# Hybrid layer: GLA, S5 and RG-LRU branches, output projection, MLP

A Trainium2 kernel in Tile, and a series of changes to it. Each change is traced through the code, then its result is given.

The kernel normalises 1024 tokens of width 1024, keeps them transposed as high and low F32R parts in `hhi` and `hlo`, and forms each projection as matmuls of high and low parts accumulated in PSUM. The generators `inproj`, `outproj` and `mlp` make up the filler `body`; the S5, RG, GLA and scale tasks sit on a heap ordered by the estimated clock `clk[0]`, and the set `done` gates what is emitted when. Most SBUF tiles have tag "s", `[P, 1024]` in fp32, and share 46 slots. PE and SP keep code order, the prologue keeps it on Activation, DVE and Pool as well, and semaphores derived from tile accesses order the engines. `outproj` adds four phases of two row blocks each, as listed in `PH`, into eight `X` tiles, and `mlp` adds its result to the same tiles.

## The inputs

The reference program's inputs, by name, type and shape:

~~~text
x: float32 [1, 1024, 1024]
attn_norm: float32 [1, 1024]
w_in: float32 [1, 1024, 2320]
gla_w_gk_up: float32 [1, 16, 256]
gla_b_gk: float32 [1, 256]
gla_norm: float32 [1, 128]
s5_lambda_re: float32 [1, 16, 64]
s5_lambda_im: float32 [1, 16, 64]
s5_log_dt: float32 [1, 16]
s5_b_re: float32 [1, 16, 64, 16]
s5_b_im: float32 [1, 16, 64, 16]
s5_c_re: float32 [1, 16, 16, 64]
s5_c_im: float32 [1, 16, 16, 64]
s5_d: float32 [1, 256]
s5_w_glu: float32 [1, 256, 256]
s5_b_glu: float32 [1, 256]
s5_norm: float32 [1, 256]
rg_conv_w: float32 [1, 4, 256]
rg_conv_b: float32 [1, 256]
rg_w_a: float32 [1, 4, 64, 64]
rg_b_a: float32 [1, 256]
rg_w_x: float32 [1, 4, 64, 64]
rg_b_x: float32 [1, 256]
rg_lambda: float32 [1, 256]
rg_norm: float32 [1, 256]
w_out: float32 [1, 1024, 1024]
mlp_norm: float32 [1, 1024]
w_up: float32 [1, 1024, 5632]
mlp_conv_w: float32 [1, 3, 2816]
mlp_conv_b: float32 [1, 2816]
w_down: float32 [1, 2816, 1024]
final_norm: float32 [1024]
~~~

## The kernel

This version passes the check below. Parts that the changes do not touch are left out, as marked.

~~~python
import heapq
import math
from contextlib import ExitStack
import concourse.bass as bass
import concourse.tile as tile
from concourse import mybir
from concourse.masks import make_identity
from concourse._compat import with_exitstack
F32 = mybir.dt.float32
F32R = mybir.dt.float32r
I32 = mybir.dt.int32
AF = mybir.ActivationFunctionType
ALU = mybir.AluOpType
PSUM = bass.MemoryType.PSUM
MUL, ADD, SUB, MAX, MIN = ALU.mult, ALU.add, ALU.subtract, ALU.max, ALU.min
P = 128
D = 1024
T = 1024
NK = D // P
DFF = 2816
NF = DFF // P
EPS = 1e-6
Q0, K0, V0, G0, GK0, S0, RX0, RG0 = 0, 256, 512, 1024, 1536, 1552, 1808, 2064
MAGIC = 12582912.0
NSLOT = 46
GFF = 2
NSC = 3
TBL = 0.4
XLAG = 2
PREP = 2
XN = 0.65
LAT = 1.0
GLAD = 1.5
GLAD2 = 2.0
POLL = 0.3
DLY = {}
@with_exitstack
def tile_hybrid_layer(
    ctx: ExitStack,
    tc: tile.TileContext,
    x, attn_norm, w_in, gla_w_gk_up, gla_b_gk, gla_norm,
    s5_lambda_re, s5_lambda_im, s5_log_dt, s5_b_re, s5_b_im, s5_c_re, s5_c_im,
# ... lines 43 to 46 left out
):
    nc = tc.nc
    G = nc.gpsimd
    dump = dump or (lambda name, ap: None)
    mark = mark or (lambda task: None)
    (attn_norm, w_in, gla_w_gk_up, gla_b_gk, gla_norm, s5_lambda_re, s5_lambda_im, s5_log_dt,
     s5_b_re, s5_b_im, s5_c_re, s5_c_im, s5_d, s5_w_glu, s5_b_glu, s5_norm, rg_conv_w, rg_conv_b,
# ... lines 54 to 62 left out
    def f32(ap):
        return ap.bitcast(F32)
    const = ctx.enter_context(tc.tile_pool(name="const", bufs=1))
    slots = ctx.enter_context(tc.tile_pool(name="slots", bufs=NSLOT))
    dram = ctx.enter_context(tc.tile_pool(name="dram", bufs=1, space=bass.MemoryType.DRAM))
    psA = ctx.enter_context(tc.tile_pool(name="psA", bufs=2, space=PSUM))
    scr_u = dram.tile([256, 8, P], F32, tag="scr_u", name="scr_u")
    scr_k = dram.tile([2, 2, 16, 8, 512], F32, tag="scr_k", name="scr_k")
    scr_y = dram.tile([256, 8, P], F32, tag="scr_y", name="scr_y")
    def fxt(shape, name, dt=F32, bufs=1):
        return const.tile(list(shape), dt, tag=name, name=name, bufs=bufs)
    ct = fxt
    def st(shape=(P, 1024), name="st", dt=F32):
        return slots.tile(list(shape), dt, tag="s", name=name)
    class Carve:
        def __init__(self, name):
            self.t, self.o, self.n = None, 1024, name
        def __call__(self, shape, dt=F32):
# ... lines 81 to 86 left out
            self.o += n
            if dt is not F32:
                ap = ap.bitcast(dt)
            if len(shape) > 2:
# ... lines 91 to 96 left out
    class Eng:
        def __init__(self, eng, key, fix, per):
            self.e, self.k, self.f, self.p = eng, key, fix, per
        def __getattr__(self, name):
            fn = getattr(self.e, name)
            def call(*a, **k):
                if name != "dma_start":
                    n = 1
                    for d in a[0].shape[1:]:
                        n *= d
                    c = self.f + n * self.p
                    busy[self.k] = max(busy[self.k], clk[0]) + c
                    tnow[0] = max(tnow[0] + c, busy[self.k]) + 0.15
                return fn(*a, **k)
            return call
    V = Eng(nc.vector, "V", 0.07, 1.04e-3)
    A = Eng(nc.scalar, "A", 0.2, 0.84e-3)
    def mm(ps, lhsT, rhs, start=True, stop=True):
        n = 1
        for d in rhs.shape[1:]:
            n *= d
        clk[0] += max(n, 256) / 2400.0 if rhs.dtype == F32R else max(n * 4, 512) / 2400.0
        nc.tensor.matmul(ps, lhsT, rhs, start=start, stop=stop)
    def tp(ps, src, idn=None):
        clk[0] += 0.11
        nc.tensor.transpose(ps, src, ident if idn is None else idn)
    heap, seq = [], [0]
    def push(t, task):
        heapq.heappush(heap, (t, seq[0], task))
        seq[0] += 1
    def spawn(gen, delay, name):
        push(clk[0] + DLY.get((name, 0), delay), [gen, name, 0])
    def run(filler):
        while True:
            if heap and heap[0][0] <= clk[0]:
                _, _, task = heapq.heappop(heap)
                tnow[0] = clk[0]
# ... lines 134 to 139 left out
                else:
                    task[2] += 1
                    d = max(d, tnow[0] - clk[0] + LAT)
                    push(clk[0] + DLY.get((task[1], task[2]), d), task)
            elif filler is not None and (mark(None), next(filler, None))[1]:
                pass
            elif heap:
                clk[0] = max(clk[0], heap[0][0])
            else:
                return
    def pm(name="pm"):
        return psA.tile([P, 512], F32, tag="mm", name=name, bufs=2)
    def sm(name="sm"):
        return psA.tile([P, 512], F32, tag="sm", name=name, bufs=2)
    def gm(name="gm"):
        return psA.tile([P, 512], F32, tag="gm", name=name, bufs=4)
    HS = [slice(0, 512), slice(512, 1024)]
    def load(ap):
        raw = st(name="raw")
        nc.sync.dma_start(raw.rearrange("p (k c) -> p k c", c=ap.shape[2]) if len(ap.shape) == 3 else raw, ap)
        return raw
    def split_raw(raw):
        hi, lo = st(name="whi", dt=F32R), st(name="wlo", dt=F32R)
        A.copy(hi, raw)
        V.tensor_tensor(lo, raw, f32(hi), op=SUB)
        return hi, lo
    def cols(src, c0, n=P, r0=0, r1=D):
        return src[r0:r1, c0:c0 + n].rearrange("(k p) c -> p k c", p=P)
    def by_k(hl):
        return tuple(a.rearrange("p (k c) -> p k c", c=P) for a in hl)
    def split_cols(src, c0):
        return by_k(split_raw(load(cols(src, c0))))
    def split_rows(src, k):
        return split_raw(load(src[k * P:(k + 1) * P, :]))
    wq = {}
    wraw = {}
    BASE = {"s": S0, "rx": RX0, "rg": RG0, "q": Q0, "k": K0, "g": G0}
    def fetch_raw(key):
        if key in wraw:
            return
        kind, i = key
        if kind == "v":
            wraw[key] = [load(cols(w_in, V0 + i * 256, 256, kk * 512, kk * 512 + 512)) for kk in range(2)]
        elif kind == "gk":
            raw = ct([P, NK, 16], "rawgk")
            nc.sync.dma_start(raw, cols(w_in, GK0, 16))
            wraw[key] = raw
        else:
            wraw[key] = load(cols(w_in, BASE[kind] + i * P))
    def fetch(key):
        if key in wq:
            return
        fetch_raw(key)
        raw = wraw[key]
        if key[0] == "v":
            wq[key] = [split_raw(r) for r in raw]
        elif key[0] == "gk":
            gh = ct([P, NK, 32], "gh", F32R)
            A.copy(gh[:, :, 0:16], raw)
            V.tensor_tensor(gh[:, :, 16:32], raw, f32(gh[:, :, 0:16]), op=SUB)
            wq[key] = gh
        else:
            wq[key] = by_k(split_raw(raw))
    order = [("s", 0), ("s", 1), ("q", 0), ("k", 0), ("gk", 0), ("v", 0), ("g", 0), ("g", 1), ("rx", 0), ("rx", 1),
             ("rg", 0), ("rg", 1), ("q", 1), ("k", 1), ("v", 1), ("g", 2), ("g", 3)]
    ident = ct([P, P], "ident")
    make_identity(nc, ident)
    ones = ct([P, P], "ones")
    V.memset(ones, 1.0)
    mhalf = ct([P, 32], "mhalf")
    V.memset(mhalf, -0.5)
    with tc.manual_schedule(engines={mybir.EngineType.SP}):
        xts = []
        cv0 = Carve("rows")
        R1, R2, R0, R3 = cv0([P, P]), cv0([P, P]), cv0([P, P]), cv0([P, P])
        for R in (R0, R3, R1, R2):
            V.memset(R, 0.0)
        def rows(t, r, src, n, w=P):
            nc.sync.dma_start(t[r:r + n, 0:w], src)
        ldt = cv0([P, 2])
        cv = Carve("s5p")
        nats = [cv([P, 2, 64]) for _ in range(4)]
        br, bi = cv([P, 8, 16]), cv([P, 8, 16])
        def s5_rows():
            nc.sync.dma_start(ldt[32:40, :], s5_log_dt.rearrange("(a b) -> a b", b=2))
            rows(R3, 0, s5_lambda_re.rearrange("(a b) p -> a (b p)", b=2), 8)
            rows(R3, 8, s5_lambda_im.rearrange("(a b) p -> a (b p)", b=2), 8)
            rows(R3, 16, rg_lambda.rearrange("(k p) -> k p", p=P), 2)
        for tt in range(8):
            xts.append(st(name="xt"))
            nc.sync.dma_start(xts[tt], xin[tt * P:(tt + 1) * P, :])
            if tt == 0:
                rows(R0, 0, attn_norm.rearrange("(k p) -> k p", p=P), 8)
            if tt in (3, 5):
                fetch_raw(order[(tt - 3) // 2])
            if tt == 3:
                s5_rows()
        for i, s_d in enumerate((s5_c_re, s5_c_im)):
            for g8 in range(2):
                nc.sync.dma_start(nats[i * 2 + g8][:, 0, :], s_d[g8 * 8:(g8 + 1) * 8].rearrange("g h p -> (g h) p"))
        for t_, s_d in ((br, s5_b_re), (bi, s5_b_im)):
            nc.sync.dma_start(t_, s_d.rearrange("(a b) p h -> (b p) a h", b=2))
        fetch_raw(order[2])
        fetch_raw(order[3])
        rows(R1, 8, mlp_norm.rearrange("(k p) -> k p", p=P), 8)
        rows(R1, 16, gla_b_gk.rearrange("(k p) -> k p", p=P), 2)
# ... lines 246 to 262 left out
    def stat_op(src, junk, n):
        ss = fxt([P, 1], "ss1", bufs=8)
        A.activation(junk, src, AF.Square, accum_out=ss)
        V.tensor_scalar(ss, ss, 1.0 / n, EPS, MUL, ADD)
        G.tensor_tensor(ss, ss, mhalf[:, 0:1], op=ALU.pow)
        return ss
    def norm_T(src_tiles, gain, h_, l_, k):
        n = len(src_tiles) * P
        ps = gm("pT")
        for j, s in enumerate(src_tiles):
            tp(ps[:, j * P:(j + 1) * P], s[:, k * P:(k + 1) * P])
        A.activation(h_, ps[:, :n], AF.Copy, scale=gain[:, k:k + 1])
        V.scalar_tensor_tensor(l_, ps[:, :n], gain[:, k:k + 1], f32(h_), MUL, SUB)
    done = set()
    def x_stats(hf):
        for tt in range(hf * 4, hf * 4 + 4):
            xt = xts[tt]
            ss = stat_op(xt, st(name="junk"), D)
            V.tensor_scalar(xt, xt, ss, None, MUL)
    def x_norm(hf):
        for k in range(NK):
            norm_T(xts[hf * 4:hf * 4 + 4], c_an, hhi[k][:, HS[hf]], hlo[k][:, HS[hf]], k)
            if k >= XLAG:
                done.add(("h", hf, k - XLAG))
            yield -3
        for k in range(NK - XLAG, NK):
            done.add(("h", hf, k))
            yield -3
    c_mn = pc1[:, 8:16]
# ... lines 292 to 309 left out
    DT = {}
    def n8(w=8):
        return cv([P, w])
    def vts(a, s1, s2, o0, o1=None, o=None, w=8):
        o = n8(w) if o is None else o
        if o1 is None:
            V.tensor_scalar(o, a, s1, None, o0)
        else:
            V.tensor_scalar(o, a, s1, s2, o0, o1)
        return o
    def vtt(a, b, op, o=None, w=8):
        o = n8(w) if o is None else o
        V.tensor_tensor(o, a, b, op=op)
        return o
    def vst(a, s, b, o0, o1, o=None, w=8):
        o = n8(w) if o is None else o
        V.scalar_tensor_tensor(o, a, s, b, o0, o1)
        return o
# ... lines 328 to 340 left out
    def exp_full(a, w=8):
        p, s = exp_parts(a, w)
        return vst(p, 1.0, s, ADD, MUL, w=w)
    sp2, sp4 = spc[:, 0:2], spc[:, 2:4]
    def params_s5():
        V.tensor_copy(R3[32:40, :].rearrange("a (b p) -> a b p", b=2),
                      ldt[32:40, :].unsqueeze(2).to_broadcast([8, 2, 64]))
        ps = sm("psR")
        tp(ps[:, 0:40], R3[0:40, :], ident[0:40, 0:40])
        V.tensor_copy(pc3, ps[:, 0:40])
        ein = n8(10)
        V.tensor_copy(ein[:, 0:8], c_ldt)
        nl = vts(c_lam, -1.0, None, MUL, w=2)
        na = vtt(nl, c_lam, MAX, w=2)
        na = vts(na, -1.0, None, MUL, o=na, w=2)
        V.tensor_copy(ein[:, 8:10], na)
        eo = exp_full(ein, w=10)
        DT["dt"], ee = eo[:, 0:8], eo[:, 8:10]
        e2 = vts(ee, 2.0, None, ADD, w=2)
        V.reciprocal(e2, e2)
        sq_ = vtt(ee, e2, MUL, w=2)
        z2 = vtt(sq_, sq_, MUL, w=2)
        pp = vts(z2, 2.0 / 17, None, MUL, w=2)
        for i in (15, 13, 11, 9, 7, 5, 3):
            pp = vst(pp, 2.0 / i, z2, ADD, MUL, o=pp, w=2)
        pp = vst(pp, 2.0, sq_, ADD, MUL, o=pp, w=2)
        sp = vts(nl, 0.0, None, MAX, w=2)
        sp = vtt(sp, pp, ADD, o=sp, w=2)
        vts(sp, 2.0, None, MUL, o=sp2, w=2)
        vts(sp, -4.0, None, MUL, o=sp4, w=2)
    Cr, Ci = cv([P, 8, 16]), cv([P, 8, 16])
    def c_transpose():
        for i, t_ in enumerate((Cr, Ci)):
            for g8 in range(2):
                nat = nats[i * 2 + g8]
                G.tensor_copy(nat[:, 1, :], nat[:, 0, :])
                ps = sm("psC")
                tp(ps[:, :P], nat.rearrange("a b p -> a (b p)"))
                pv = ps[:, :P].rearrange("q (a b h) -> q a b h", b=2, h=16)
                A.mul(t_[0:64, g8 * 4:(g8 + 1) * 4, :], pv[0:64, :, 0, :], 1.0 - 2.0 * i)
                A.mul(t_[64:128, g8 * 4:(g8 + 1) * 4, :], pv[64:128, :, 1, :], 1.0 - 2.0 * i)
        done.add("C")
        return
        yield
    def params():
        for R, pc in ((R1, pc1), (R2, pc2)):
            ps = sm("psR")
            tp(ps[:, :P], R)
            V.tensor_copy(pc, ps[:, :P])
        V.tensor_scalar(hv[:, 0:2], c_ba, 0.5, None, MUL)
        V.tensor_scalar(hv[:, 2:4], c_bx, 0.5, None, MUL)
        V.tensor_scalar(hv[:, 4:6], c_bglu, 0.5, None, MUL)
        V.tensor_scalar(hv[:, 6:8], c_sn, 0.5, None, MUL)
        V.tensor_scalar(hv[:, 8:9], c_gn, 0.5, None, MUL)
        done.add("params")
        return
        yield
    S5 = {}
    def s5_tables():
        dt = DT["dt"]
        aa = vtt(c_lre, dt, MUL)
        p_, s_ = exp_parts(aa)
        ea = vst(p_, 1.0, s_, ADD, MUL)
        em1 = vtt(p_, s_, MUL, o=p_)
        yield -2
        em1 = vst(s_, -1.0, em1, ADD, ADD, o=em1)
        th = vtt(c_lim, dt, MUL)
        nn = vts(th, 1.0 / (2 * math.pi), MAGIC, MUL, ADD)
        nn = vts(nn, -MAGIC, None, ADD, o=nn)
        yield -2
# ... lines 411 to 447 left out
        def cmul(o_re, o_im, a_re, a_im, b_re, b_im, tmps, eng=V):
            u1, u2 = tmps
            eng.tensor_tensor(u1, a_im, b_im, op=MUL)
            eng.tensor_tensor(u2, a_re, b_im, op=MUL)
            eng.tensor_tensor(o_re, a_re, b_re, op=MUL)
            eng.tensor_tensor(o_im, a_im, b_re, op=MUL)
            eng.tensor_tensor(o_re, o_re, u1, op=SUB)
            eng.tensor_tensor(o_im, o_im, u2, op=ADD)
        pt = [cv([P, 8, 4]) for i in range(4)]
        yield -2
        def bc(ap, n):
            return ap.unsqueeze(2).to_broadcast([P, 8, n])
        m = 1
        while m < 8:
            cmul(pw[:, 0, :, m + 1:2 * m + 1], pw[:, 1, :, m + 1:2 * m + 1],
                 pw[:, 0, :, 1:m + 1], pw[:, 1, :, 1:m + 1],
# ... lines 464 to 487 left out
        yield -2
        while m < P:
            mr, mi = n8(), n8()
            cmul(mr, mi, cosT[:, :, m - 1], sinT[:, :, m - 1], ur, ui, (pt[2][:, :, 0], pt[3][:, :, 0]))
# ... lines 492 to 499 left out
        yield 0.0
        while "C" not in done:
            yield -1
        def outer(o_re, o_im, a_re, a_im, pre, pim, t1, t2):
            cmul(o_re, o_im, a_re, a_im, pre, pim, (t1, t2))
# ... lines 505 to 511 left out
        def bj(ap):
            return ap.unsqueeze(2).to_broadcast(sh4)
        yield -2
        def bh(ap):
            return ap.unsqueeze(3).to_broadcast(sh4)
# ... lines 517 to 543 left out
        for q2 in range(2):
            Kp = st((P, 240, 4), "Kp")
            G.memset(Kp[0:32, 0:112, :], 0.0)
            for q in range(2):
                ps = sm("psK")
                pv = ps.rearrange("a (g n) -> a g n", n=256)
                for i in range(2):
                    gp = q2 * 4 + q * 2 + i
                    lr = Bdr[:, gp].rearrange("a b h -> a (b h)")
                    li = Bdi[:, gp].rearrange("a b h -> a (b h)")
                    mm(pv[0:32, i, 0:16], lr, Cr[:, gp, :], start=True, stop=False)
                    mm(pv[0:32, i, 0:16], li, Ci[:, gp, :], start=False, stop=True)
                    er = Er[:, gp, 0:7, :].rearrange("a d h -> a (d h)")
                    ei = Ei[:, gp, 0:7, :].rearrange("a d h -> a (d h)")
                    mm(pv[0:32, i, 16:128], lr, er, start=True, stop=False)
                    mm(pv[0:32, i, 16:128], li, ei, start=False, stop=True)
                A.copy(Kp[0:32, 112:240, q * 2:q * 2 + 2].rearrange("p n a -> p a n"), pv[0:32, :, 0:128])
            kd = Kp[0:32, 112:128, :].rearrange("p n a -> p a n")
            V.tensor_tensor(kd, kd, dg[:, q2 * 4:q2 * 4 + 4], op=ADD)
            k0 = Kp[0:32, 112:240, :]
            win = bass.AP(k0.tensor, k0.offset, [list(k0.ap[0]), [-64, 8], [1, 512]])
            nc.sync.dma_start(scr_k[q2].rearrange("b h j n -> (b h) j n"), win)
            Mt.append(st((P, 2, 512), f"Mt{q2}"))
# ... lines 567 to 589 left out
        dump("cosT", cosT[:, 0, :])
        S5.update(done=True, Mt=Mt, WTr=WTr, WTi=WTi, Ez=Ez, cosT=cosT, sinT=sinT, rho=rho)
    rgs, GL, osb = {}, {}, {}
    ut, U, vts_ = {}, {}, {}
    yrg, ys5 = [], []
    def evac(kind, i, hf, ps):
        sl = HS[hf]
        if kind == "s":
            if i not in ut:
                ut[i] = st((P, 8, P), "ut")
            A.copy(ut[i][:, :, hf * 64:(hf + 1) * 64], ps.rearrange("p (c j) -> p j c", j=8))
            if hf == 1:
                nc.sync.dma_start(scr_u[i * P:(i + 1) * P], ut[i])
                U[i] = st((P, 8, P), f"U{i}")
                nc.sync.dma_start(U[i], scr_u[i * P:(i + 1) * P].rearrange("(g h) j c -> (h j) g c", h=16))
        elif kind == "rx":
            if hf == 0:
                rgs["xb", i] = fxt([P, 3 + T], "xb", bufs=2)
                rgs["xc", i] = st(name="xc")
                V.memset(rgs["xb", i][:, 0:3], 0.0)
            A.copy(rgs["xb", i][:, 3 + hf * 512:3 + (hf + 1) * 512], ps)
            A.activation(rgs["xc", i][:, sl], ps, AF.Identity, bias=c_cb[:, i:i + 1], scale=c_cw[:, 6 + i:7 + i])
            if hf == 1:
                spawn(rg_task(i), 0.0, f"rg{i}")
        elif kind == "rg":
            if hf == 0:
                rgs["gl", i] = st(name="gl")
            A.activation(rgs["gl", i][:, sl], ps, AF.Gelu_apprx_tanh)
        elif kind in "qk":
            if hf == 0:
                GL[kind, i] = st(name=kind + "s")
            A.copy(GL[kind, i][:, sl], ps)
            if kind == "q" and hf == 0:
                spawn(gla_gate(i), 0.5, f"gate{i}")
            if kind == "k" and hf == 1:
                spawn(gla_task(i), 0.0, f"gla{i}")
        elif kind == "g":
            if hf == 0:
                GL["sg", i] = st(name="sg")
            sg = GL["sg", i][:, sl]
            A.activation(sg, ps, AF.Tanh, scale=0.5)
            V.scalar_tensor_tensor(sg, sg, 1.0, ps, ADD, MUL)
    def inproj():
        steps = [(order[i], hf) for hf in range(2) for i in range(3)]
        steps += [(key, hf) for key in order[3:] for hf in range(2)]
        for key, hf in steps:
            if key[0] in ("rx", "rg"):
                while "params" not in done:
                    yield False
            if hf == 0:
                o = order.index(key)
                for a in range(o, min(o + (2 if o else 1), len(order))):
                    fetch(order[a])
                for a in range(o + 2, min(o + 3, len(order))):
                    fetch_raw(order[a])
            kind, i = key
            if kind == "v":
                vts_[i, hf] = st((P, 4, 256), f"v{i}")
                for tt in range(hf * 4, hf * 4 + 4):
                    ps = pm("pv")
                    sl = slice(tt * P, (tt + 1) * P)
                    for k in range(NK):
                        wh, wl = (a[:, (k % 4) * 256:(k % 4 + 1) * 256] for a in wq[key][k // 4])
                        mm(ps[:, :256], hhi[k][:, sl], wh, k == 0, False)
                        mm(ps[:, :256], hhi[k][:, sl], wl, False, False)
                        mm(ps[:, :256], hlo[k][:, sl], wh, False, k == NK - 1)
                        if k % 2:
                            yield True
                    A.copy(vts_[i, hf][:, tt % 4, :], ps[:, :256])
            elif kind == "gk":
                ps = pm("pgk")
                if hf == 0:
                    GL["gkl"] = st(name="gkl")
                    G.memset(GL["gkl"], 0.0)
                for k in range(NK):
                    mm(ps[0:32, :], wq[key][:, k, :], hhi[k][:, HS[hf]], k == 0, False)
                    mm(ps[0:32, :], wq[key][:, k, :], hlo[k][:, HS[hf]], False, k == NK - 1)
                    yield True
                A.copy(GL["gkl"][0:32, HS[hf]], ps[0:32, :])
                if hf == 1:
                    gla_setup()
            else:
                hi, lo = wq[key]
                ps = pm("pj")
                for k in range(NK):
                    while ("h", hf, k) not in done:
                        yield False
                    mm(ps, hi[:, k, :], hhi[k][:, HS[hf]], k == 0, False)
                    mm(ps, hi[:, k, :], hlo[k][:, HS[hf]], False, False)
                    mm(ps, lo[:, k, :], hhi[k][:, HS[hf]], False, k == NK - 1)
                    yield True
                evac(kind, i, hf, ps)
            if hf == 1:
                done.add(key)
    rst = {}
    def rs_rows(name, src, n):
        t_ = ct([P, P], "rst_" + name)
        G.memset(t_, 0.0)
        ps = sm("psT")
        tp(ps[0:n, 0:P], src)
        A.copy(t_[0:n, :], ps[0:n, 0:P])
        rst[name] = t_
    def rs_bcast(name, idx):
        ps = sm("psB")
        for j, r in enumerate(idx):
            mm(ps[:, j * P:(j + 1) * P], ident[:, r:r + 1].to_broadcast([P, P]), rst[name])
        return ps
    gsc = {}
    def group_scale(name, ys, scale, keys):
        while any(key not in done for key in keys):
            yield -1
        rs = gsc[name] = ct([P, 8], "rs_" + name)
        sqs = []
        for c2 in range(2):
# ... lines 704 to 708 left out
        for q in range(2):
            ps = sm("psq")
            for i in range(4):
                t0 = (q * 4 + i) * P
                mm(ps[:, i * P:(i + 1) * P], sqs[0][:, t0:t0 + P], ones)
            V.tensor_scalar(rs[:, q * 4:(q + 1) * 4], ps.rearrange("p (i c) -> p i c", c=P)[:, :, 0],
                            scale, EPS, MUL, ADD)
        G.tensor_tensor(rs, rs, mhalf[:, 0:8], op=ALU.pow)
        done.add(("rs", name))
    def rg_weights():
        cv2 = Carve("smw")
        rgw = cv2([P, 2, 2, P])
        rgs["wg"] = wg = cv2([P, 2, 256])
        G.memset(rgw, 0.0)
        for gi, wsrc in enumerate((rg_w_a, rg_w_x)):
            for h2 in range(2):
                hs = slice(h2 * 64, (h2 + 1) * 64)
                nc.sync.dma_start(rgw[hs, :, gi, hs], wsrc.rearrange("(c h) i j -> h i c j", h=2)[h2])
        nc.sync.dma_start(wg, s5_w_glu.rearrange("(k p) c -> p k c", p=P))
        rgs["w"] = rgw
    def rg_task(c2):
# ... lines 730 to 751 left out
        V.tensor_tensor_scan(xc, nw, ti, 0.0, MUL, ADD)
        while ("rg", c2) not in done:
            yield -1
        V.tensor_tensor(xc, xc, rgs["gl", c2], op=MUL)
        yrg.append(xc)
        done.add(("rgy", c2))
    y2 = {}
    def s5_half(q):
        while not (S5.get("done") and ("s", q) in done):
            yield -1
        yield 0.0
# ... lines 763 to 784 left out
        S_ = st((P, 2, 4, P), "Sq")
# ... lines 786 to 797 left out
        for b in range(2):
            ps = sm("psY")
            for i in range(4):
# ... lines 801 to 803 left out
                for ri in range(2):
                    mm(pg, Ez[ri * 2 + q][:, g // 2, g % 2, :], S_[:, ri, g // 2, :], False, ri == 1 and i == 3)
            A.activation(yg[:, b * 4:(b + 1) * 4, :], ps.rearrange("p (i c) -> p i c", c=P), AF.Gelu_apprx_tanh)
            yield 0.3
        nc.sync.dma_start(scr_y[q * P:(q + 1) * P].rearrange("(g h) t c -> (h t) g c", h=16), yg)
        y2[q] = st((P, 8, P), f"y2{q}")
        nc.sync.dma_start(y2[q], scr_y[q * P:(q + 1) * P])
        done.add(("y2", q))
    def s5_glu():
        while not (("y2", 0) in done and ("y2", 1) in done):
            yield -1
        yield 8.0
        wg = rgs["wg"]
        for c2 in range(2):
# ... lines 818 to 827 left out
            V.scalar_tensor_tensor(ys5[c2].rearrange("p (c t) -> p t c", t=8), tg, 1.0, y2[c2], ADD, MUL)
        done.add("s5y")
    def gla_setup():
        wgk = fxt([P, 256], "wgk")
# ... lines 832 to 845 left out
    def gla_gate(p):
        while ("gk", 0) not in done or "params" not in done:
            yield -1
        gkl, wgk = GL["gkl"], GL["wgk"]
# ... lines 850 to 905 left out
    def gla_task(p):
        while ("b", p) not in GL or (p == 1 and ("gla", 0) not in done):
            yield -1
        mk, scb = GL["mk"], GL["scb"]
        rsg = ct([P, 8, 2], f"rsg{p}")
        S_prev = None
        while ("v", p) not in done:
            yield -1
        nxt = gla_prep(p, 0)
        for hf in range(2):
# ... lines 916 to 924 left out
            for i in range(4):
# ... lines 926 to 952 left out
                for h2 in range(2):
                    mm(pov[:, h2, cl], vt[:, h2 * P:(h2 + 1) * P], sc[:, h2, :], i % 2 == 0 and h2 == 0,
                       i % 2 == 1 and h2 == 1 and S_in is None)
                if S_in is not None:
                    mm(pov[:, :, cl], S_in, hb[:, i].rearrange("p a c -> p (a c)"), False, i % 2 == 1)
                if i % 2 == 1:
# ... lines 959 to 961 left out
                    spawn(gla_norm(p, hf, b8, rsg, sq), 2.0, f"gn{p}{hf}{i}")
                if hf == 0 and i == PREP:
                    nxt = gla_prep(p, 1)
                yield GLAD2
        done.add(("gla", p))
    def gla_norm(p, hf, b8, rsg, sq):
        pq = sm("pq")
# ... lines 969 to 971 left out
        V.tensor_scalar(rsg[:, b8 - 1:b8 + 1, :], pq.rearrange("p (a b c) -> p a b c", a=2, b=2)[:, :, :, 0],
                        1.0 / P, EPS, MUL, ADD)
        if b8 % 4 != 3:
            return
        r_ = rsg[:, hf * 4:hf * 4 + 4, :]
        G.tensor_tensor(r_, r_, mhalf[:, 0:8].rearrange("p (a b) -> p a b", a=4), op=ALU.pow)
        yield 5.0
        nm = f"g{p}{hf}"
        rs_rows(nm, r_.rearrange("p a b -> p (a b)"), 8)
        yield 3.0
        ot = osb[p, hf]
        for h2 in range(2):
            ps = rs_bcast(nm, [i * 2 + h2 for i in range(4)])
            V.tensor_tensor(ot[:, h2, :], ot[:, h2, :], ps, op=MUL)
        for h2 in range(2):
            while ("g", p * 2 + h2) not in done:
                yield -1
            V.tensor_tensor(ot[:, h2, :], ot[:, h2, :], GL["sg", p * 2 + h2][:, HS[hf]], op=MUL)
        done.add(("o", p, hf))
    yh, yl, wo, X = {}, {}, {}, []
    def split(src, gain, hi, lo):
        A.activation(hi, src, AF.Copy, scale=gain)
        V.scalar_tensor_tensor(lo, src, gain, f32(hi), MUL, SUB)
    def split_y(k, srcs, gn):
        yh[k], yl[k] = st(name=f"yh{k}", dt=F32R), st(name=f"yl{k}", dt=F32R)
        n = T // len(srcs)
        for i, src in enumerate(srcs):
            split(src, gn, yh[k][:, i * n:(i + 1) * n], yl[k][:, i * n:(i + 1) * n])
    def prep_out(ph):
        k0, need = PH[ph]
        while any(key not in done for key in need):
            yield -1
        for k in (k0, k0 + 1):
            wo[k] = split_rows(w_out, k)
            if ph == 0:
                split_y(k, [yrg[k - 6]], c_rn[:, k - 6:k - 5])
            elif ph == 1:
                split_y(k, [ys5[k - 4]], hv[:, 6 + k - 4:7 + k - 4])
            else:
                split_y(k, [osb[k // 2, hf][:, k % 2, :] for hf in range(2)], hv[:, 8:9])
        if ph == 0:
            for tt in range(8):
                X.append(st(name=f"X{tt}"))
                nc.sync.dma_start(X[tt], xin[tt * P:(tt + 1) * P, :])
        done.add(("split", ph))
        if ph < 3:
            spawn(prep_out(ph + 1), 0.0, f"prep{ph + 1}")
    PH = [(6, [("rgy", 0), ("rgy", 1), ("g", 3)]), (4, ["s5y"]), (0, [("o", 0, 0), ("o", 0, 1)]),
          (2, [("o", 1, 0), ("o", 1, 1)])]
    def outproj():
        spawn(prep_out(0), 0.0, "prep0")
        for ph in range(4):
            while ("split", ph) not in done or (ph < 2 and ("rs", "rs"[ph]) not in done):
                yield False
            k0 = PH[ph][0]
            for tt in range(8):
                sl = slice(tt * P, (tt + 1) * P)
                for cf in range(2):
                    ps = pm("po2")
                    for j, k in enumerate((k0, k0 + 1)):
                        whi, wlo = wo[k]
                        mm(ps, yh[k][:, sl], whi[:, HS[cf]], j == 0, False)
                        mm(ps, yh[k][:, sl], wlo[:, HS[cf]], False, False)
                        mm(ps, yl[k][:, sl], whi[:, HS[cf]], False, j == 1)
                        yield True
                    xs_ = X[tt][:, HS[cf]]
                    if ph < 2:
                        V.scalar_tensor_tensor(xs_, ps, gsc["rs"[ph]][:, tt:tt + 1], xs_, MUL, ADD)
                    else:
                        V.tensor_tensor(xs_, xs_, ps, op=ADD)
                if ph == 3:
                    xn = st(name="xn")
                    ss = stat_op(X[tt], xn, D)
                    V.tensor_scalar(xn, X[tt], ss, None, MUL)
                    xns.append(xn)
                    if tt % 4 == 3:
                        spawn(h2_norm(tt // 4), 3.0, f"h2n{tt // 4}")
    gh2, gl2, xns = {}, {}, []
    def h2_norm(hf):
        if hf == 1:
            ff_fetch(0)
        for k in range(0, NK, 2):
            hi, lo = st((P, 2, 512), "h2hi", F32R), st((P, 2, 512), "h2lo", F32R)
            for i in range(2):
                gh2[hf, k + i], gl2[hf, k + i] = hi[:, i, :], lo[:, i, :]
        for k in range(NK):
            norm_T(xns[hf * 4:hf * 4 + 4], c_mn, gh2[hf, k], gl2[hf, k], k)
            yield 0.6
        done.add(("h2", hf))
    pdn = [0]
    def pd():
        pdn[0] += 1
        return pm("pd") if pdn[0] % 2 else sm("pd")
    FW, FB = {}, {}
    def ff_fetch(f):
        if f < NF and f not in FW:
            FW[f] = split_cols(w_up, f * P) + split_cols(w_up, DFF + f * P)
    def ff(f, hf):
        sl = HS[hf]
        o0 = hf * 512
        while ("h2", hf) not in done:
            yield False
        if hf == 0:
# ... lines 1075 to 1083 left out
        for i, nm in enumerate(("pu", "pg")):
            ps = gm(nm)
            hi, lo = w[2 * i], w[2 * i + 1]
            for k in range(NK):
                mm(ps, hi[:, k, :], gh2[hf, k], k == 0, False)
                mm(ps, hi[:, k, :], gl2[hf, k], False, False)
                mm(ps, lo[:, k, :], gh2[hf, k], False, k == NK - 1)
                yield True
            pss.append(ps)
            if i == 0:
# ... lines 1094 to 1101 left out
    def down(fs, fnb=None):
        for tt in range(8):
            sl = slice(tt * P, (tt + 1) * P)
            for cf in range(2):
                ps = pd()
                for j, f in enumerate(fs):
# ... lines 1108 to 1110 left out
                    mm(ps, al[:, sl], dh[:, HS[cf]], False, j == len(fs) - 1)
                    yield True
                xs_ = X[tt][:, HS[cf]]
                V.tensor_tensor(xs_, xs_, ps, op=ADD)
            if fnb is not None:
                xo = st(name="xo")
                ss = stat_op(X[tt], xo, D)
                V.scalar_tensor_tensor(xo, X[tt], ss, fnb, MUL, MUL)
                nc.sync.dma_start(yout[tt * P:(tt + 1) * P, :], xo)
    def mlp():
        groups = [list(range(g, min(g + GFF, NF))) for g in range(0, NF, GFF)]
        prev = None
        for g_ in groups:
            if prev is None:
                steps = [(f, hf) for hf in range(2) for f in g_]
            else:
                steps = [(f, hf) for f in g_ for hf in range(2)]
            for f, hf in steps:
                yield from ff(f, hf)
            if prev is not None:
                yield from down(prev)
            prev = g_
        fnb = st(name="fnb")
        nc.sync.dma_start(fnb, final_norm.unsqueeze(0).to_broadcast([P, D]))
        yield from down(prev, fnb)
    def whole():
        yield from inproj()
        yield from outproj()
        yield from mlp()
    ET = mybir.EngineType
    with tc.manual_schedule(engines={ET.PE, ET.SP}):
        body = whole()
        with tc.manual_schedule(engines={ET.Activation, ET.DVE, ET.Pool}):
            ps = sm("psR")
            tp(ps[:, 0:8], R0[0:8, :], ident[0:8, 0:8])
            V.tensor_copy(c_an, ps[:, 0:8])
            x_stats(0)
            fetch(order[0])
            for k, _ in enumerate(x_norm(0)):
                if k >= XLAG:
                    next(body)
            fetch(order[1])
            x_stats(1)
            params_s5()
        clk[0] = 17.0
        spawn(s5_tables(), 3.0, "tab")
        spawn(c_transpose(), 8.0, "ctr")
        rg_weights()
        spawn(x_norm(1), 3.0, "xn1")
        spawn(params(), 10.0, "params")
        spawn(s5_half(0), 20.0, "s50")
        spawn(s5_half(1), 20.0, "s51")
        spawn(s5_glu(), 20.0, "glu")
        spawn(group_scale("r", yrg, 1.0 / 256, [("rgy", 0), ("rgy", 1)]), 20.0, "gsr")
        spawn(group_scale("s", ys5, 0.25 / 256, ["s5y"]), 20.0, "gss")
        run(body)
_INS = ['x', 'attn_norm', 'w_in', 'gla_w_gk_up', 'gla_b_gk', 'gla_norm', 's5_lambda_re', 's5_lambda_im',
        's5_log_dt', 's5_b_re', 's5_b_im', 's5_c_re', 's5_c_im', 's5_d', 's5_w_glu', 's5_b_glu', 's5_norm',
        'rg_conv_w', 'rg_conv_b', 'rg_w_a', 'rg_b_a', 'rg_w_x', 'rg_b_x', 'rg_lambda', 'rg_norm', 'w_out',
        'mlp_norm', 'w_up', 'mlp_conv_w', 'mlp_conv_b', 'w_down', 'final_norm']
_OUTS = [((1, 1024, 1024), 'float32')]
def kernel(**inputs):
    import numpy as _np
    import concourse.bacc as _bacc
    import concourse.tile as _tile
    from concourse import mybir as _mybir
    from concourse.bass_utils import run_bass_kernel_spmd as _run
    nc = _bacc.Bacc("TRN2", target_bir_lowering=False, num_devices=1)
    arrays, args = {}, []
    for name in _INS:
        a = _np.ascontiguousarray(inputs[name])
        arrays[f"in_{name}_dram"] = a
        args.append(nc.dram_tensor(f"in_{name}_dram", a.shape, _mybir.dt.from_np(a.dtype), kind="ExternalInput").ap())
    for i, (shape, dtype) in enumerate(_OUTS):
        dt = _mybir.dt.from_np(_np.dtype(dtype))
        args.append(nc.dram_tensor(f"out_{i}_dram", shape, dt, kind="ExternalOutput").ap())
    with _tile.TileContext(nc) as tc:
        tile_hybrid_layer(tc, *args)
    r = _run(nc, [arrays], core_ids=[0])
    return r.results[0]["out_0_dram"]
TCKW = dict(schedule_with_timeline_sim=True)
~~~

## The check

Each version is built for the chip and then run in the instruction-level simulator with its race detector on. The run must end, and the outputs must be finite and agree with the reference within bounds. A version can fail by a data race (a PSUM bank conflict among them), a semaphore race, a deadlock, NaN or inf, wrong values, a read of memory that it has not written, or a refusal by the build. The simulator fills memory that was never written with NaN and refuses most reads of bytes that still belong to an earlier tile. Tile gives a tile its slot at its first write; tiles of one tag take their slots in the order in which the code first writes them, while other ready work may be reordered; a deadlock over slots is found when the kernel is built.

## Change 1, to the kernel above

This one passes the check and is taken as given; some later changes start from it.

~~~diff
--- before.py
+++ after.py
@@ -200,8 +200,8 @@
             wq[key] = gh
         else:
             wq[key] = by_k(split_raw(raw))
-    order = [("s", 0), ("s", 1), ("q", 0), ("k", 0), ("gk", 0), ("v", 0), ("g", 0), ("g", 1), ("rx", 0), ("rx", 1),
-             ("rg", 0), ("rg", 1), ("q", 1), ("k", 1), ("v", 1), ("g", 2), ("g", 3)]
+    order = [("s", 0), ("s", 1), ("q", 0), ("k", 0), ("gk", 0), ("v", 0), ("g", 0), ("g", 1), ("q", 1), ("k", 1),
+             ("v", 1), ("rx", 0), ("rx", 1), ("rg", 0), ("rg", 1), ("g", 2), ("g", 3)]
     ident = ct([P, P], "ident")
     make_identity(nc, ident)
     ones = ct([P, P], "ones")
@@ -373,7 +373,6 @@
         for i, t_ in enumerate((Cr, Ci)):
             for g8 in range(2):
                 nat = nats[i * 2 + g8]
-                G.tensor_copy(nat[:, 1, :], nat[:, 0, :])
                 ps = sm("psC")
                 tp(ps[:, :P], nat.rearrange("a b p -> a (b p)"))
                 pv = ps[:, :P].rearrange("q (a b h) -> q a b h", b=2, h=16)
@@ -1003,9 +1002,9 @@
             yield -1
         for k in (k0, k0 + 1):
             wo[k] = split_rows(w_out, k)
-            if ph == 0:
+            if k0 == 6:
                 split_y(k, [yrg[k - 6]], c_rn[:, k - 6:k - 5])
-            elif ph == 1:
+            elif k0 == 4:
                 split_y(k, [ys5[k - 4]], hv[:, 6 + k - 4:7 + k - 4])
             else:
                 split_y(k, [osb[k // 2, hf][:, k % 2, :] for hf in range(2)], hv[:, 8:9])
@@ -1016,14 +1015,15 @@
         done.add(("split", ph))
         if ph < 3:
             spawn(prep_out(ph + 1), 0.0, f"prep{ph + 1}")
-    PH = [(6, [("rgy", 0), ("rgy", 1), ("g", 3)]), (4, ["s5y"]), (0, [("o", 0, 0), ("o", 0, 1)]),
+    PH = [(4, ["s5y", ("g", 3)]), (0, [("o", 0, 0), ("o", 0, 1)]), (6, [("rgy", 0), ("rgy", 1)]),
           (2, [("o", 1, 0), ("o", 1, 1)])]
+    GS = {4: "s", 6: "r"}
     def outproj():
         spawn(prep_out(0), 0.0, "prep0")
         for ph in range(4):
-            while ("split", ph) not in done or (ph < 2 and ("rs", "rs"[ph]) not in done):
+            k0 = PH[ph][0]
+            while ("split", ph) not in done or (k0 in GS and ("rs", GS[k0]) not in done):
                 yield False
-            k0 = PH[ph][0]
             for tt in range(8):
                 sl = slice(tt * P, (tt + 1) * P)
                 for cf in range(2):
@@ -1035,8 +1035,8 @@
                         mm(ps, yl[k][:, sl], whi[:, HS[cf]], False, j == 1)
                         yield True
                     xs_ = X[tt][:, HS[cf]]
-                    if ph < 2:
-                        V.scalar_tensor_tensor(xs_, ps, gsc["rs"[ph]][:, tt:tt + 1], xs_, MUL, ADD)
+                    if k0 in GS:
+                        V.scalar_tensor_tensor(xs_, ps, gsc[GS[k0]][:, tt:tt + 1], xs_, MUL, ADD)
                     else:
                         V.tensor_tensor(xs_, xs_, ps, op=ADD)
                 if ph == 3:
@@ -1149,9 +1149,13 @@
             for k, _ in enumerate(x_norm(0)):
                 if k >= XLAG:
                     next(body)
-            fetch(order[1])
+                if k == 5:
+                    fetch(order[1])
             x_stats(1)
+            fetch(order[2])
             params_s5()
+            for nat in nats:
+                G.tensor_copy(nat[:, 1, :], nat[:, 0, :])
         clk[0] = 17.0
         spawn(s5_tables(), 3.0, "tab")
         spawn(c_transpose(), 8.0, "ctr")
@@ -1184,7 +1188,7 @@
     for i, (shape, dtype) in enumerate(_OUTS):
         dt = _mybir.dt.from_np(_np.dtype(dtype))
         args.append(nc.dram_tensor(f"out_{i}_dram", shape, dt, kind="ExternalOutput").ap())
-    with _tile.TileContext(nc) as tc:
+    with _tile.TileContext(nc, schedule_with_timeline_sim=True) as tc:
         tile_hybrid_layer(tc, *args)
     r = _run(nc, [arrays], core_ids=[0])
     return r.results[0]["out_0_dram"]
~~~

## Change 2, to the kernel above

~~~diff
--- before.py
+++ after.py
@@ -373,7 +373,6 @@
         for i, t_ in enumerate((Cr, Ci)):
             for g8 in range(2):
                 nat = nats[i * 2 + g8]
-                G.tensor_copy(nat[:, 1, :], nat[:, 0, :])
                 ps = sm("psC")
                 tp(ps[:, :P], nat.rearrange("a b p -> a (b p)"))
                 pv = ps[:, :P].rearrange("q (a b h) -> q a b h", b=2, h=16)
~~~

The change removes the Pool copy of `nat[:, 0, :]` into `nat[:, 1, :]` from `c_transpose`, leaving the transposes and the scaled copies into `Cr` and `Ci` as they were. Two things are to be checked: whether both halves of each `nat` are written before `tp` reads them, and whether partitions 64 to 127 of `pv` hold the C values that `A.mul` takes.

Each entry of `nats` is `cv([P, 2, 64])`. The DMA in the prologue writes `nats[i * 2 + g8][:, 0, :]`, half 0 on all 128 partitions. The line taken out was the writer of half 1. `tp` is handed `nat.rearrange("a b p -> a (b p)")`, 128 columns of which 64 to 127 are half 1. So half of the columns that `tp` reads were never written, and the simulator holds NaN there.

The Trainium skill's page "TensorE: Matmul & The Clock Gate" gives the PE transpose as `out = in.T @ identity`, so output partition q is made from input column q. Partitions 0 to 63 of `ps` come from half 0, and the first `A.mul`, on `pv[0:64, :, 0, :]`, takes finite C values.

Partitions 64 to 127 come from half 1, and every element there is NaN. The second `A.mul` reads `pv[64:128, :, 1, :]`, 64 partitions of 4 times 16 values, and all of them are NaN. This happens in the first pass, at `i` 0 and `g8` 0, so the `A.mul` for odd groups of `Cr` reads NaN.

Verdict: it produces NaN or inf.

Result: the version produced NaN or inf.

~~~text
NonfiniteError: psC_468 has 4096 nan elements, 100%
~~~

## Change 3, on top of change 1

~~~diff
--- before.py
+++ after.py
@@ -373,6 +373,7 @@
         for i, t_ in enumerate((Cr, Ci)):
             for g8 in range(2):
                 nat = nats[i * 2 + g8]
+                G.tensor_copy(nat[:, 1, :], nat[:, 0, :])
                 ps = sm("psC")
                 tp(ps[:, :P], nat.rearrange("a b p -> a (b p)"))
                 pv = ps[:, :P].rearrange("q (a b h) -> q a b h", b=2, h=16)
@@ -629,10 +630,10 @@
             A.activation(sg, ps, AF.Tanh, scale=0.5)
             V.scalar_tensor_tensor(sg, sg, 1.0, ps, ADD, MUL)
     def inproj():
-        steps = [(order[i], hf) for hf in range(2) for i in range(3)]
-        steps += [(key, hf) for key in order[3:] for hf in range(2)]
+        steps = [(order[0], 0), (order[1], 0), (order[0], 1), (order[1], 1)]
+        steps += [(key, hf) for key in order[2:] for hf in range(2)]
         for key, hf in steps:
-            if key[0] in ("rx", "rg"):
+            if key[0] != "s":
                 while "params" not in done:
                     yield False
             if hf == 0:
~~~

The change adds a `nat` copy back to `c_transpose` beside the prologue one, runs both halves of the two "s" keys first in `inproj`, and makes every other key wait for "params". Two things are to be checked: whether `params()` can finish while `inproj` yields False, and whether the resulting order of first writes lets every tile of tag "s" get a slot.

`params()` tests nothing in `done`, and its `return` stands before its only `yield`, so its first turn runs it through `done.add("params")`. It is spawned at `clk[0] = 17.0` with delay 10.0 and an empty `DLY`, hence at 27.0. When the filler yields False, `run` sets `clk[0] = max(clk[0], heap[0][0])`, so the task gets its turn without `inproj`; the ("h", 1, k) keys that (`order[0]`, 1) now needs sooner come from `x_norm(1)` on the heap in the same way. The prologue emits the matmuls of the first "s" step, and after 17.0 three "s" steps still precede ("q", 0), each of 24 matmuls costing at least 512/2400, or 5.12. The clock then stands at 32.36 or more, and the gate is already open.

In the version it starts from, the step (`order[2]`, 0) wrote `whi` and `wlo` of ("k", 0) and then `qs` before `U[0]` and `U[1]`. Now these three follow `U[1]`, while the one raw tile of ("k", 0) is held longer. At `U[0]` and `U[1]` two fewer slots are held, and once `qs` is written the held tiles are the same kinds. Keys from `order[3]` on keep their sequence.

The extra `nat` copy rewrites half 1 with the same half 0 before `tp`, so the values stand.

Verdict: it passes the check.

Result: the version passed the check.

## Change 4, on top of change 1

~~~diff
--- before.py
+++ after.py
@@ -1035,8 +1035,8 @@
                         mm(ps, yl[k][:, sl], whi[:, HS[cf]], False, j == 1)
                         yield True
                     xs_ = X[tt][:, HS[cf]]
-                    if k0 in GS:
-                        V.scalar_tensor_tensor(xs_, ps, gsc[GS[k0]][:, tt:tt + 1], xs_, MUL, ADD)
+                    if ph < 2:
+                        V.scalar_tensor_tensor(xs_, ps, gsc["rs"[ph]][:, tt:tt + 1], xs_, MUL, ADD)
                     else:
                         V.tensor_tensor(xs_, xs_, ps, op=ADD)
                 if ph == 3:
~~~

The change makes the accumulation into `X` in `outproj` choose its scale by `ph` and `"rs"[ph]` instead of by `k0` and `GS`. Two things are to be checked: whether `gsc["rs"[ph]]` is the scale of the branch whose rows `PH[ph]` selects, and whether the wait at the head of each phase covers the `gsc` entry that the phase reads.

In the version it starts from, `PH` gives `k0` the values 4, 0, 6, 2, and `prep_out` fills `yh` and `yl` from `ys5` for 4 and 5, from `yrg` for 6 and 7, and from `osb` for 0 to 3. `"rs"[0]` is "r" and `"rs"[1]` is "s". Phase 0 therefore scales the S5 product by `gsc["r"]`, a statistic of `yrg`. Phase 1 scales GLA rows by `gsc["s"]`, although `gla_norm` has already multiplied `ot` by its own factors. Phase 2, the RG rows, falls to `V.tensor_tensor(xs_, xs_, ps, op=ADD)` and gets no scale. Only phase 3 is right.

The wait still goes by `GS[k0]`: phase 0 tests ("rs", "s"), phase 1 tests no scale, phase 2 tests ("rs", "r"). Phase 1's `gsc["s"]` was covered one phase earlier, but phase 0 reads `gsc["r"]` untested.

That is a second fault. Phase 0 waits for ("g", 3), which `order` puts after the "rx" and "rg" keys, so `gsc["r"]` is likely finished by then, and a finished `gsc["r"]` is still the per-token factor of another branch. Three of four phases add wrong terms to `X`, which `stat_op`, the MLP and `yout` take over: finite, wrong outputs.

Verdict: it gives wrong values.

Result: the version gave wrong values.

~~~text
output 0 (1, 1024, 1024): relative error 7.110e-01 (under 2e-2 is asked for); farthest at (0, 684, 31): -6.37033224105835 for 24.76250457763672
~~~

## Change 5, to the kernel above

~~~diff
--- before.py
+++ after.py
@@ -1149,9 +1149,13 @@
             for k, _ in enumerate(x_norm(0)):
                 if k >= XLAG:
                     next(body)
-            fetch(order[1])
+                if k == 5:
+                    fetch(order[1])
             x_stats(1)
+            fetch(order[2])
             params_s5()
+            for nat in nats:
+                G.tensor_copy(nat[:, 1, :], nat[:, 0, :])
         clk[0] = 17.0
         spawn(s5_tables(), 3.0, "tab")
         spawn(c_transpose(), 8.0, "ctr")
~~~

The change moves `fetch(order[1])` into the `x_norm(0)` loop, fetches `order[2]` before `params_s5`, and adds prologue copies of each `nat`, keeping those in `c_transpose`. Two things are to be checked: whether the repeated copies leave `nat[:, 1, :]` correct and ordered before `tp`, and whether the earlier `whi` and `wlo` writes leave a slot order of tag "s" that can complete.

The prologue DMA writes `nat[:, 0, :]`. Both copies read that half and write `nat[:, 1, :]` on the same partitions. The Trainium skill's "GPSIMD Engine Reference" says that core k serves partitions 16k to 16k+15 of every instruction, so one core writes each partition both times, with equal values. `tp` follows the second copy in the code and reads what it wrote, so the dependency on `nat` holds `tp` back until that copy is done.

The raw tile of `order[1]` is loaded at `tt` 5, and that of `order[2]` by the printed `fetch_raw(order[2])`. At `k == 5` the tiles in use that the printed lines show are 8 `xts`, at most 16 for `hhi` and `hlo`, 3 raws, 4 for two pairs of `whi` and `wlo`, and the carves `rows` (514 columns) and `s5p` (1024): 33 of 46.

At `fetch(order[2])` four `xts` are finished, up to 4 `junk` tiles and a third pair have come, and one raw is used up: 34. `inproj` wrote this pair at (`order[1]`, 0), at `clk[0]` 17.0, before the first heap task at 20.0. There `fetch` now returns at `if key in wq`, with the same tiles held.

Verdict: it passes the check.

Result: the version passed the check.
